# A change to a kernel

A Trainium2 kernel in Tile for eight cores. Each change is traced through the code before it is run; then its result is given, and at the end why.

## The inputs

From the reference program:

~~~python
D_MODEL = 1024
BATCH = 1
SEQ = 256
DEPTH = 2
CTX_LEN = 256
GRID_W = 64
HEAD_DIM = 64
ROPE_BASE = 10000.0
Q_BLOCK = 128
EPS = 1e-6
N_MOD = 9
N_BRANCH = 4
BRANCH_W = D_MODEL // 2
A_Q_HEADS = BRANCH_W // HEAD_DIM
A_KV_HEADS = 2
A_GROUP = A_Q_HEADS // A_KV_HEADS
B_CH = BRANCH_W
CONV_W = 31
C_HEADS = BRANCH_W // (2 * HEAD_DIM)
C_V_DIM = 2 * HEAD_DIM
D_GROUPS = 4
D_GROUP_CH = BRANCH_W // D_GROUPS
D_FF = 256 * ((8 * D_MODEL // 3 + 255) // 256)
ATTN_SCALE = HEAD_DIM ** -0.5
IN_SIZES = (A_Q_HEADS * HEAD_DIM, A_KV_HEADS * HEAD_DIM, A_KV_HEADS * HEAD_DIM,
            2 * B_CH,
            C_HEADS * 2 * HEAD_DIM, C_HEADS * 2 * HEAD_DIM, C_HEADS * C_V_DIM,
            D_GROUPS * D_GROUP_CH,
            N_BRANCH * D_MODEL)
IN_COLS = sum(IN_SIZES)
kernel_name = 'hybrid_prefix_dit_block'
_drawn_inputs = setup_float32
def setup_float32(seed: int = 0) -> dict:
    key = jax.random.key(0)
    ks = jax.random.split(key, 21)
    def nrm(k, shape, scale):
        return jax.random.normal(k, shape, jnp.float32) * scale
    return {
        'x': nrm(ks[0], (BATCH, SEQ, D_MODEL), 1.0),
        'c': nrm(ks[1], (BATCH, D_MODEL), 1.0),
        'ctx': nrm(ks[2], (BATCH, CTX_LEN, D_MODEL), 1.0),
        'c_ctx': nrm(ks[3], (D_MODEL,), 1.0),
        'ada_w': nrm(ks[4], (DEPTH, D_MODEL, N_MOD * D_MODEL), 0.5 * D_MODEL ** -0.5),
        'ada_b': nrm(ks[5], (DEPTH, N_MOD * D_MODEL), 0.01),
        'norm_g': 1.0 + nrm(ks[6], (DEPTH, 3, D_MODEL), 0.02),
        'ffn_w1': nrm(ks[7], (DEPTH, 2, D_MODEL, D_FF), D_MODEL ** -0.5),
        'ffn_w3': nrm(ks[8], (DEPTH, 2, D_MODEL, D_FF), D_MODEL ** -0.5),
        'ffn_w2': nrm(ks[9], (DEPTH, 2, D_FF, D_MODEL), D_FF ** -0.5),
        'w_in': nrm(ks[10], (DEPTH, D_MODEL, IN_COLS), D_MODEL ** -0.5),
        'qk_norm_a': 1.0 + nrm(ks[11], (DEPTH, 2, HEAD_DIM), 0.02),
        'conv_w': nrm(ks[12], (DEPTH, CONV_W, B_CH), CONV_W ** -0.5),
        'conv_b': nrm(ks[13], (DEPTH, B_CH), 0.01),
        'conv_ln_g': 1.0 + nrm(ks[14], (DEPTH, B_CH), 0.02),
        'conv_ln_b': nrm(ks[15], (DEPTH, B_CH), 0.01),
        'diff_lam': nrm(ks[16], (DEPTH, 4, HEAD_DIM), 0.1),
        'diff_subln_g': 1.0 + nrm(ks[17], (DEPTH, C_V_DIM), 0.02),
        'w_branch': nrm(ks[18], (DEPTH, N_BRANCH, BRANCH_W, D_MODEL), BRANCH_W ** -0.5),
        'w_out': nrm(ks[19], (DEPTH, D_MODEL, D_MODEL), D_MODEL ** -0.5),
        'final_g': 1.0 + nrm(ks[20], (D_MODEL,), 0.02),
    }
def setup_float32(seed=0):
    import zlib
    import numpy as np
    out = dict(_drawn_inputs(seed))
    spreads = {}
    factors = {'ada_b': 3.831,
     'norm_g': 6.366,
     'qk_norm_a': 8.0,
     'conv_b': 30.493,
     'conv_ln_g': 31.728,
     'conv_ln_b': 60.013,
     'diff_lam': 3.535,
     'diff_subln_g': 27.154,
     'final_g': 8.793}
    for name, (base, spread) in spreads.items():
        noise = np.random.default_rng([zlib.crc32(name.encode()), seed]).standard_normal(out[name].shape)
        drawn = base * np.exp(spread * noise) if base else spread * noise
        out[name] = jnp.asarray(drawn.astype(out[name].dtype))
    for name, factor in factors.items():
        out[name] = (out[name] * factor).astype(out[name].dtype)
    return out
def setup_inputs():
    return {k: jnp.asarray(v).astype(jnp.bfloat16) for k, v in setup_float32(0).items()}
~~~

## The kernel

This version passes the check below. Parts that the changes do not touch are left out, as marked.

~~~python
import math
import ml_dtypes
import numpy as np
import concourse.bass as bass
from concourse import mybir
from concourse.kernels.custom_comms import mesh
AF = mybir.ActivationFunctionType
OP = mybir.AluOpType
AX = mybir.AxisListType
BF = mybir.dt.bfloat16
F16 = mybir.dt.float16
F32 = mybir.dt.float32
I32 = mybir.dt.int32
SYNC = mybir.DependencyInfo(mybir.DependencyClass.Sync, mybir.DependencyReason.DATA)
RG = [list(range(8))]
EIGHT = ("core_a", "core_b", "hbm")
EPS = 1e-6
class _Event:
    def __init__(self):
        self.done, self.t = False, 0.0
    def set(self, t):
        self.done, self.t = True, t
class _Thread:
    def __init__(self, gen, prio, t):
        self.gen, self.prio, self.t = gen, prio, t
        self.need, self.end, self.last = None, _Event(), None
class _Order:
    BANKS = 7
    def __init__(self):
        self.free = {"P": 0.0, "A": 0.0, "V": 0.0, "G": 0.0}
        self.threads, self.cur = [], None
        self.banks = [0.0] * self.BANKS
    def spawn(self, gen, prio=None):
        th = _Thread(gen, self.cur.prio if prio is None else prio, self.cur.t if self.cur else 0.0)
        self._step(th)
        if not th.end.done:
            self.threads.append(th)
        return th.end
    def _step(self, th):
        old, self.cur = self.cur, th
        try:
            th.need = next(th.gen)
        except StopIteration:
            th.end.set(th.t)
        self.cur = old
    def cost(self, e, d):
        th = self.cur
        st = max(th.t + (0.17 if th.last == "P" != e else 0.0), self.free[e])
        self.free[e] = st + d
        th.t, th.last = st + d + (0.0 if e == "P" else 0.13), e
    def fill(self, gap):
        n = int(min(gap, 4.0) / 0.27)
        for _ in range(n):
            self.keep_warm()
        self.free["P"] += 0.27 * n
    def run(self):
        while self.threads:
            best = None
            for th in self.threads:
                n = th.need
                if isinstance(n, _Event):
                    if not n.done:
                        continue
                    st = max(th.t, n.t)
                elif n == "bank":
                    if len(self.banks) <= (0 if th.prio < 3 else 2):
                        continue
                    st = max(th.t, min(self.banks))
                else:
                    st = max(th.t + (0.17 if th.last == "P" != n else 0.0), self.free[n])
                k = (st + 0.02 * th.prio, th.prio)
                if best is None or k < best[0]:
                    best = (k, th, st)
            assert best is not None, [(t.prio, t.need) for t in self.threads]
            _, th, st = best
            if th.need == "P" and st - self.free["P"] > 0.8:
                self.fill(st - self.free["P"] - 0.4)
            if isinstance(th.need, _Event):
                th.t = st
            elif th.need == "bank":
                self.banks.remove(min(self.banks))
                th.t = st
            self._step(th)
            if th.end.done:
                self.threads.remove(th)
class _Eng:
    def __init__(self, order, key, eng, base, per):
        self.o, self.k, self.e, self.base, self.per = order, key, eng, base, per
    def __getattr__(self, name):
        fn = getattr(self.e, name)
        def call(*a, **kw):
            yield self.k
            fn(*a, **kw)
            n = max([int(np.prod(x.shape[1:])) for x in a if hasattr(x, "shape")])
            self.o.cost(self.k, self.base + self.per * n)
        return call
def input_shard_spec():
    return {
        "x": (None, EIGHT, None),
        "c": (None, EIGHT),
# ... lines 101 to 112 left out
def _tables():
    c16 = np.zeros((128, 4, 128), np.float16)
    c16[:, 0] = np.eye(128)
    c16[:, 1] = 1.0 / 1024
    for b in range(2):
        c16[b * 64:(b + 1) * 64, 2, b * 64:(b + 1) * 64] = 1.0 / 64
        for q in range(4):
            for j in range(16):
                m = b * 64 + q * 16 + j
                if q % 2 == 0:
                    c16[m + 16, 3, m] = -1.0
                else:
                    c16[m - 16, 3, m] = 1.0
    t = np.arange(256)
    row, col = (t // 64).astype(np.float32), (t % 64).astype(np.float32)
    inv = (10000.0 ** (-np.arange(0, 32, 2, dtype=np.float32) / 32)).astype(np.float32)
    ar, ac = row[:, None] * inv, col[:, None] * inv
    ang = np.concatenate([ar, ar, ac, ac], -1).astype(np.float32)
    cs = np.stack([np.tile(np.cos(ang).T, (2, 1)), np.tile(np.sin(ang).T, (2, 1))], 1).astype(np.float32)
    i = np.arange(128)
    a = 2 * np.pi * (np.outer(i, i) % 128) / 128
    C, S = np.cos(a) / np.sqrt(128), np.sin(a) / np.sqrt(128)
    dc = np.zeros((128, 2, 128))
    for half in range(2):
        dc[:, half, :64] = C[:, half * 64:half * 64 + 64]
        dc[:, half, 64:] = S[:, half * 64:half * 64 + 64]
    a = 2 * np.pi * (np.outer(t, t) % 256) / 256
    dt_ = np.stack([np.cos(a) / 16, -np.sin(a) / 16])
    dt_ = dt_.reshape(2, 2, 128, 256).transpose(2, 0, 1, 3)
    return c16, cs, dc.astype(np.float16), np.ascontiguousarray(dt_).astype(np.float16)
def kernel(tc, ins, outs):
    nc = tc.nc
    out = outs[0]
    pid = nc.partition_id()
    c16n, csn, dcn, dtn = _tables()
    c16_d = nc.inline_tensor(c16n, name="tab_c16")
    cs_d = nc.inline_tensor(csn, name="tab_cs")
    dc_d = nc.inline_tensor(dcn, name="tab_dc")
    dt_d = nc.inline_tensor(dtn, name="tab_dt")
    ep = np.ones((2, 2, 256), np.float32)
    hi = np.float32(EPS).astype(ml_dtypes.bfloat16)
    ep[0, 0], ep[1, 0] = np.float32(hi), np.float32(EPS) - np.float32(hi)
    ep_d = nc.inline_tensor(ep.astype(ml_dtypes.bfloat16), name="tab_eps")
    import contextlib
    es = contextlib.ExitStack()
    with es:
        cst = es.enter_context(tc.sbuf_pool(name="cst", bufs=1))
        wff = es.enter_context(tc.sbuf_pool(name="wff", bufs=2))
        wad = es.enter_context(tc.sbuf_pool(name="wad", bufs=2))
        wmx = es.enter_context(tc.sbuf_pool(name="wmx", bufs=2))
        act = es.enter_context(tc.sbuf_pool(name="act", bufs=2))
        psp = es.enter_context(tc.psum_pool(name="psp", bufs=7))
        pswarm = es.enter_context(tc.psum_pool(name="pswarm", bufs=1))
        order = _Order()
        spawn, cost = order.spawn, order.cost
        V = _Eng(order, "V", nc.vector, 0.07, 0.00104)
        A = _Eng(order, "A", nc.scalar, 0.14, 0.00064)
        warm = pswarm.tile([128, 512], F32, name="warm")
        def keep_warm():
            nc.tensor.matmul(warm[:], ident, c16[:].rearrange("p a f -> p (a f)"), start=True, stop=True)
        order.keep_warm = keep_warm
        def bank():
            return psp.tile([128, 512], F32, name="ps")
        def ps():
            yield "bank"
            return bank()
        def rel(n=1):
            order.banks += [order.cur.t] * n
        def mm(o, lhsT, rhs, quarter=False, half=False, **kw):
            nc.tensor.matmul(o, lhsT, rhs, **kw)
            n = int(np.prod(rhs.shape[1:]))
            cost("P", max(n / 1950.0, 0.03) / (4 if quarter else 2 if half else 1))
        def wait(t):
            order.cur.t += t
            return
            yield
        dma = nc.sync.dma_start
        chain = []
        def wdma(out, in_, depth=3):
            i = nc.sync.dma_start(out=out, in_=in_)
            if len(chain) >= depth:
                tc.add_manual_dep(i.ins, chain[-depth].ins.name, SYNC, reason="weight pacing")
            chain.append(i)
        def bc(v):
            return v.unsqueeze(2).broadcast_to([128, 8, 32])
        def b3(ap):
            return ap.rearrange("p (c t) -> p c t", t=32)
        ccol = cst.tile([128, 2], BF, name="ccol")
        nc.scalar.dma_start(out=ccol[:, 0:1], in_=ins["c"].rearrange("o p -> p o"))
        nc.scalar.dma_start(out=ccol[:, 1:2], in_=ins["c_ctx"].rearrange("(p o) -> p o", o=1))
        seed = cst.tile([128, 1], F32, name="seed")
        nc.vector.memset(seed[:], 0.0)
        nc.scalar.activation(seed[:], seed[:], AF.Tanh)
        c16 = cst.tile([128, 4, 128], F16, name="c16")
        ident, ones, blk, prot = (c16[:, i, :] for i in range(4))
        ada = {}
        def load_ada(l, j):
            t = wad.tile([128, 3072], BF, name="ada")
            for a in range(3):
                o = j * 3072 + a * 1024
                wdma(out=t[:, a * 1024:(a + 1) * 1024], in_=ins["ada_w"][l, :, o:o + 1024], depth=4 if not l and not j else 3)
            ada[l, j] = t
        load_ada(0, 0)
        xin = act.tile([64, 1024], BF, name="xin", tag="gt1", bufs=1)
# ... lines 217 to 219 left out
        pA = cst.tile([128, 128], BF, name="pA")
        pB = cst.tile([128, 128], BF, name="pB")
# ... lines 222 to 225 left out
        eps2 = cst.tile([2, 2, 256], BF, name="eps2")
# ... lines 227 to 229 left out
        def one_small():
            if small:
                small.pop(0)()
        def load_ffn(l, i):
            w13 = wff.tile([128, 8, 2, 352], BF, name="w13")
            w2 = wff.tile([128, 3, 1024], BF, name="w2")
# ... lines 236 to 247 left out
        def sm(**kw):
            small.append(lambda: dma(**kw))
# ... lines 250 to 259 left out
        dl = act.tile([128, 2, 4, 64], BF, name="dl", tag="gt0", bufs=1)
        sm(out=dl[:], in_=ins["diff_lam"].rearrange("a b f -> (a b f)").unsqueeze(0).broadcast_to([128, 512]).rearrange("p (a b f) -> p a b f", a=2, b=4))
        load_ada(0, 1)
        cs = cst.tile([128, 2, 256], F32, name="cs")
        sm(out=cs[:], in_=cs_d[:])
        csh = cst.tile([128, 2, 128], F32, name="csh")
        sm(out=csh[:], in_=cs_d[:, :, bass.ds((pid % 2) * 128, 128)])
        dct = cst.tile([128, 128], F16, name="dct")
        sm(out=dct[:], in_=dc_d[:, bass.ds(pid % 2, 1), :].rearrange("p a f -> p (a f)"))
        dtt = cst.tile([128, 2, 2, 256], F16, name="dtt")
        sm(out=dtt[:], in_=dt_d[:])
        cb = cst.tile([1, 2, 64], BF, name="cb")
        sm(out=cb[:], in_=ins["conv_b"].rearrange("(o l) f -> o l f", o=1))
        mixw = {}
        def load_mix(l):
            w = wmx.tile([128, 8, 1344], BF, name="win")
            s = ins["w_in"][l].rearrange("(k p) f -> p k f", p=128)
            o = 0
            def part(start, n):
                nonlocal o
                for k in range(0, 8, 512 // n):
                    ks = slice(k, k + 512 // n)
                    wdma(out=w[:, ks, o:o + n], in_=s[:, ks, bass.ds(start, n)])
                one_small()
                one_small()
                o += n
# ... lines 286 to 295 left out
                part(pid * 128 + 3840 + n * 1024, 128)
            wb = ins["w_branch"][l][:, :, bass.ds(pid * 128, 128)]
            aa = wmx.tile([128, 8, 128], BF, name="waa")
            bb = wmx.tile([128, 8, 128], BF, name="wbb")
            dd = wmx.tile([128, 8, 128], BF, name="wdd")
            cc = wmx.tile([128, 4, 128], BF, name="wcc")
            for t, n in ((bb, 1), (dd, 3), (aa, 0)):
                for h in range(2):
                    wdma(out=t[h * 64:h * 64 + 64], in_=wb[n].rearrange("(r p) f -> p r f", p=64))
            wdma(out=cc[:], in_=wb[2].rearrange("(r p) f -> p r f", p=128))
            wo = wmx.tile([128, 1024], BF, name="wo")
            wdma(out=wo[:], in_=ins["w_out"][l])
            mixw[l] = (w, aa, bb, cc, dd, wo)
        load_mix(0)
        while small:
            one_small()
        PAR, MOD, NT, KV, DG, LAM, SG, hgb, yps, EV = {}, {}, {}, {}, {}, {}, {}, {}, {}, {}
        H = {s: cst.tile([128, 256], F32, name=f"h{s}") for s in (0, 1)}
        sil = cst.tile([128, 2], F32, name="silc")
        sc4 = cst.tile([128, 2, 2], F16, name="sc4")
        parT = cst.tile([128, 128], F32, name="parT")
        par2 = cst.tile([128, 128], F32, name="par2")
        GQ = cst.tile([128, 2], F32, name="gq")
        for s in (0, 1):
            yps[s] = cst.tile([128, 288], F16, name=f"yp{s}")
            nc.gpsimd.memset(yps[s][:], 0.0)
        def setup_a():
            yield from A.activation(sil[:], ccol[:], AF.Tanh, scale=0.5)
            yield from V.scalar_tensor_tensor(sil[:], sil[:], 1.0, ccol[:], OP.add, OP.mult)
            yield from V.tensor_scalar(sil[:], sil[:], 0.5, None, OP.mult)
            yield from V.tensor_copy(sc4[:, :, 0], sil[:])
            yield from V.tensor_tensor(sc4[:, :, 1], sil[:], sc4[:, :, 0], OP.subtract)
        def setup_x():
            p = yield from ps()
            yield "P"
            for k in range(8):
                mm(p[:, k * 64:(k + 1) * 64], xin[:, k * 128:(k + 1) * 128], ident[0:64, 0:64], start=True, stop=True)
            for s in (1, 0):
                yield from V.tensor_copy(b3(H[s][:]), p[:].rearrange("p (c t) -> p c t", t=64)[:, :, s * 32:s * 32 + 32])
            rel()
            p = yield from ps()
            EV["x"].set(order.cur.t)
            yield "P"
            mm(p[:, 0:128], pA[:], ident, start=True, stop=True)
            yield from V.tensor_copy(parT[:], p[:, 0:128])
            rel()
        def setup_b():
            p = yield from ps()
            yield "P"
            mm(p[:, 0:128], pB[:], ident, start=True, stop=True)
            yield from V.tensor_copy(par2[:], p[:, 0:128])
            rel()
            yield from V.tensor_scalar(GQ[:], par2[:, 72:74], 0.375, None, OP.mult)
        def lambdas(l):
            li = 0.8 - 0.6 * math.exp(-0.3 * l)
            pr = act.tile([128, 2, 64], F32, name="lpr", tag="t5h", bufs=6)
            dlv = dl[:, l].rearrange("p (a b) f -> p a b f", b=2)
            yield from V.tensor_tensor(pr[:], dlv[:, :, 0, :], dlv[:, :, 1, :], OP.mult)
            sm_ = act.tile([128, 2], F32, name="lsm")
            yield from V.tensor_reduce(sm_[:], pr[:], AX.X, OP.add)
            ex = act.tile([128, 2], F32, name="lex")
            yield from A.activation(ex[:], sm_[:], AF.Exp)
            lam = cst.tile([128, 1], F32, name=f"lam{l}")
            yield from V.tensor_tensor(lam[:], ex[:, 1:2], ex[:, 0:1], OP.subtract)
            yield from V.tensor_scalar(lam[:], lam[:], -li, None, OP.add)
            LAM[l] = lam
        def mix_consts(l):
            li = 0.8 - 0.6 * math.exp(-0.3 * l)
            sg = cst.tile([128, 1], F32, name=f"sg{l}")
            yield from V.tensor_scalar(sg[:], par2[:, 74 + l:75 + l], 1.0 - li, None, OP.mult)
            SG[l] = sg
            hg = cst.tile([64, 2], F32, name=f"hg{l}")
            for a in range(2):
                yield from V.tensor_scalar(hg[:, a:a + 1], par2[0:64, 78 + 2 * a + l:79 + 2 * a + l], 0.5, None, OP.mult)
            hgb[l] = hg
            dg = act.tile([128, 16, 64], F16, name="dg", bufs=1)
            idt = act.tile([128, 64], F16, name="idt", bufs=1)
            yield from V.tensor_tensor(idt[:], ident[:, 0:64], ident[:, 64:128], OP.add)
            for j in range(0, 16, 4):
                yield from V.scalar_tensor_tensor(
                    dg[:, j:j + 4], idt[:].unsqueeze(1).broadcast_to([128, 4, 64]), 0.5,
                    par2[:, 82 + 16 * l + j:86 + 16 * l + j].unsqueeze(2).broadcast_to([128, 4, 64]), OP.mult, OP.mult)
            DG[l] = dg
        def mods(l, j):
            t = ada[l, j]
            p = yield from ps()
            yield "P"
            for i in range(24):
                mm(p[:, i * 4:i * 4 + 4], t[:, i * 128:(i + 1) * 128], sc4[:].rearrange("p a b -> p (a b)"),
                   start=True, stop=True)
            mine = act.tile([128, 48], F32, name="mmine")
            yield from V.tensor_reduce(mine[:], p[:, 0:96].rearrange("p (f b) -> p f b", b=2), AX.X, OP.add)
            rel()
            ev = act.tile([128, 8, 48], F32, name="mev", bufs=1)
            mesh.tile_mesh_allgather_device(tc, ev[:], mine[:], "R p f -> S p R f", replica_groups=RG, stream="m")
            yield from wait(1.9 if (l, j) == (0, 0) else 5.5)
            red = act.tile([128, 3, 8, 2], F32, name="mred")
            yield from V.tensor_reduce(red[:].rearrange("p a b c -> p (a b c)"), ev[:].rearrange("p r f -> p f r"), AX.X, OP.add)
            bsrc = (parT if l == 0 else par2)[:, j * 24:(j + 1) * 24].rearrange("p (a b) -> p a b", b=8)
            m = cst.tile([128, 2, 3, 8], F32, name=f"mod{l}{j}")
            g = parT[:, 72 + (l * 3 + j) * 8:80 + (l * 3 + j) * 8]
            for s in (1, 0):
                yield from V.tensor_tensor(m[:, s], red[:, :, :, s], bsrc, OP.add)
                yield from V.scalar_tensor_tensor(m[:, s, 1, :], m[:, s, 1, :], 1.0, g, OP.add, OP.mult)
            yield from V.tensor_scalar(m[:, :, 2, :], m[:, :, 2, :], 0.5 if j == 1 else 0.25, None, OP.mult)
            MOD[l, j] = m
        def rsqrt(v, P, N, tag, bufs):
            y = act.tile([P, N], F32, name="rqa", tag=tag, bufs=bufs)
            yield from V.tensor_scalar(y[:].bitcast(I32), v.bitcast(I32), -0.5, 1597463007.0, OP.mult, OP.add)
            a = act.tile([P, N], F32, name="rqt", tag=tag, bufs=bufs)
            yield from V.tensor_tensor(a[:], y[:], y[:], OP.mult)
            yield from V.tensor_tensor(a[:], a[:], v, OP.mult)
            q = act.tile([P, N], F32, name="rqb", tag=tag, bufs=bufs)
            yield from V.scalar_tensor_tensor(q[:], a[:], -10.0 / 3, a[:], OP.add, OP.mult)
            yield from V.scalar_tensor_tensor(q[:], q[:], 5.0, y[:], OP.add, OP.mult)
            return q
        def rstd_of(h):
            sq = act.tile([128, 256], BF, name="nsq", tag="t5h", bufs=6)
            yield from A.activation(sq[:], h[:], AF.Square)
            p = yield from ps()
            yield "P"
            for k in range(8):
                mm(p[:, 0:32], ones, sq[:, k * 32:(k + 1) * 32], start=(k == 0), stop=False)
            mm(p[:, 0:32], eps2[:, 0, 0:128], eps2[:, 1, 0:32], start=False, stop=True)
            r = yield from rsqrt(p[:, 0:32], 128, 32, "rq32", 8)
            rel()
            return r
        def norm_ag(s, l, j):
            order.cur.prio = 0.2 * s if (l, j) != (0, 0) else 0.2 - 0.2 * s
            h = H[s]
            r = spawn(rstd_of_ev(h, rs_ := []))
            ha = act.tile([128, 256], F32, name="nha", tag="t1k", bufs=10)
            if (l, j) == (0, 0):
                yield r
                rsb = rs_[0][:].unsqueeze(1).broadcast_to([128, 8, 32])
                yield from V.scalar_tensor_tensor(b3(ha[:]), b3(h[:]), 0.375, rsb, OP.mult, OP.mult)
                yield EV["mod", l, j]
                m = MOD[l, j]
                yield from V.tensor_tensor(b3(ha[:]), b3(ha[:]), bc(m[:, s, 1, :]), OP.mult)
            else:
                yield EV["mod", l, j]
                m = MOD[l, j]
                yield from V.scalar_tensor_tensor(b3(ha[:]), b3(h[:]), 0.375, bc(m[:, s, 1, :]), OP.mult, OP.mult)
                yield r
                rsb = rs_[0][:].unsqueeze(1).broadcast_to([128, 8, 32])
                yield from V.tensor_tensor(b3(ha[:]), b3(ha[:]), rsb, OP.mult)
            n16 = act.tile([128, 256], F16, name="n16")
            yield from V.tensor_tensor(b3(n16[:]), b3(ha[:]), bc(m[:, s, 0, :]), OP.add)
            nt = act.tile([128, 8, 256], F16, name=f"nt{s}", bufs=1)
            mesh.tile_mesh_allgather_device(tc, nt[:], n16[:], "R p f -> S p R f", replica_groups=RG, stream=f"s{s}")
            NT[s] = nt[:].rearrange("p r (c t) -> p r c t", t=32)
            yield from wait(3.4)
            order.cur.prio = 1.2 if s == 0 else (1.0 if (l, j) in ((0, 0), (0, 1)) else 2.0)
        def rstd_of_ev(h, box):
            box.append((yield from rstd_of(h)))
        def half_add(s, send, i, p):
            rc = act.tile([128, 8, 128], F16, name=f"rc{s}", tag="ye", bufs=4)
            mesh.tile_mesh_alltoall_device(tc, rc[:], send[:], replica_groups=RG, stream=f"{'st'[i]}{s}")
            order.cur.prio = 0.2 * s
            yield from wait(2.6)
            yield "P"
            o = slice(i * 128, i * 128 + 128)
            for r in range(8):
                mm(p[:, o], ident, rc[:, r, :], start=(r == 0), stop=(r == 7))
            yield from V.tensor_tensor(H[s][:, o], H[s][:, o], p[:, o], OP.add)
        def evac1(send, p, d, s, l, j):
            o = send[:].rearrange("p s (c t) -> p c s t", t=32)[:, d % 4]
            i = p[:, (d % 2) * 256:(d % 2) * 256 + 256].rearrange("p (s t) -> p s t", t=32)
            g = MOD[l, j][:, s, 2, d:d + 1]
            if d % 2 == 0:
                yield from A.activation(o, i, AF.Copy, scale=g)
            else:
                yield from V.tensor_scalar(o, i, g, None, OP.mult)
        def evac2(send, p, d, s, l, j):
            e = spawn(evac1(send, p, d, s, l, j))
            yield from evac1(send, p, d + 1, s, l, j)
            yield e
            rel()
        def send_add(s, l, j, chunk, what):
            halves = []
            pr = []
            def finish(i, ends, send):
                for e in ends:
                    yield e
                if i:
                    EV[what, s, l, j // 2].set(order.cur.t)
                if not pr:
                    pr.append((yield from ps()))
                yield from half_add(s, send, i, pr[0])
            for i in range(2):
                send = act.tile([128, 8, 128], F16, name=f"sd{i}{s}", bufs=1)
# ... lines 487 to 497 left out
        MS = (128, 128, 96)
        def ffn(s, l, i):
# ... lines 500 to 502 left out
            hh = act.tile([128, 3, 256], F16, name=f"hh{s}", bufs=1)
            def post(m, p):
                M = MS[m]
                st = act.tile([128, 256], F32, name="fsil", tag="t1k", bufs=10)
                yield from A.activation(st[0:M], p[0:M, 0:256], AF.Tanh, scale=0.5)
                yield from V.scalar_tensor_tensor(st[0:M], st[0:M], 1.0, p[0:M, 0:256], OP.add, OP.mult)
                yield from V.tensor_tensor(hh[0:M, m, :], st[0:M], p[0:M, 256:512], OP.mult)
                rel()
            ends = []
            for m in range(3):
                M = MS[m]
# ... lines 514 to 522 left out
            def chunk(p, c, d):
                for m in range(3):
                    M = MS[m]
                    mm(p[:, c * 256:(c + 1) * 256], w2[0:M, m, d * 128:d * 128 + 128], hh[0:M, m, :],
                       start=(m == 0), stop=(m == 2))
            yield from send_add(s, l, 2 * i, chunk, "ffn")
        OA, OVA, OVC, OQA, OQC, OKC, OD, OG = 0, 128, 192, 320, 448, 576, 704, 832
        def conv_part(s, l, Y):
# ... lines 531 to 536 left out
            th = act.tile([64, 256], F32, name="cth", tag="t1k", bufs=10)
# ... lines 538 to 550 left out
            st = act.tile([128, 2, 2], F32, name="cst2", bufs=2)
            yc = act.tile([128, 128], F32, name="cyc", bufs=2)
            jk = act.tile([128, 64], F16, name="cjk", bufs=2)
# ... lines 554 to 556 left out
            ev = act.tile([128, 8, 4], F32, name="cev", bufs=2)
            mesh.tile_mesh_allgather_device(tc, ev[:], st[:].rearrange("p a t -> p (a t)"), "R p f -> S p R f", replica_groups=RG, stream="c")
            yield from A.copy(yc[:], p[:, 0:128])
            rel()
            yield from wait(3.0)
            s4 = act.tile([128, 2, 2], F32, name="cs4")
            yield from V.tensor_reduce(s4[:].rearrange("p a t -> p (a t)"), ev[:].rearrange("p r f -> p f r"), AX.X, OP.add)
            yield from V.tensor_scalar(s4[:], s4[:], 1.0 / 512, None, OP.mult)
            var = act.tile([128, 2], F32, name="cvar")
            yield from V.tensor_tensor(var[:], s4[:, 0, :], s4[:, 0, :], OP.mult)
            yield from V.tensor_tensor(var[:], s4[:, 1, :], var[:], OP.subtract)
            yield from V.tensor_scalar(var[:], var[:], 0.0, EPS, OP.max, OP.add)
            rs = yield from rsqrt(var[:], 128, 2, "rqc", 8)
            yield from V.tensor_scalar(rs[:], rs[:], 0.375, None, OP.mult)
            nm = act.tile([128, 2], F32, name="cnm")
            yield from V.scalar_tensor_tensor(nm[:], s4[:, 0, :], -1.0, rs[:], OP.mult, OP.mult)
            xn = act.tile([128, 2, 64], F16, name="cxn")
# ... lines 574 to 579 left out
            th2 = act.tile([64, 256], F32, name="cth2", tag="t1k", bufs=10)
            u = act.tile([64, 256], F32, name="cu", tag="t1k", bufs=10)
# ... lines 582 to 587 left out
        def split(dst, src, lo):
            yield from A.copy(dst[0], src)
            if lo:
                yield from V.tensor_tensor(dst[1], src, dst[0], OP.subtract)
        def rope(src, n, cst_, lo, tag):
            hi = act.tile([128, n], F16, name="rhi" + tag, tag="t5h", bufs=6)
            p2 = yield from ps()
            yield from A.copy(hi[:], src)
            yield "P"
            mm(p2[:, 0:n], prot, hi[:], start=True, stop=not lo)
            if lo:
                lw = act.tile([128, n], F16, name="rlo" + tag, tag="t5h", bufs=6)
# ... lines 600 to 602 left out
            t1 = act.tile([128, n], F32, name="rt1" + tag, tag="t1k", bufs=10)
            t2 = act.tile([128, n], F32, name="rt2" + tag, tag="t1k", bufs=10)
            yield from V.tensor_tensor(t1[:], src, cst_[:, 0, :], OP.mult)
            yield from V.tensor_tensor(t2[:], p2[:, 0:n], cst_[:, 1, :], OP.mult)
            rel()
            return t1, t2
        def kv_tiles(l):
            if l not in KV:
                ka = act.tile([64, 512], F16, name="ka", bufs=1)
                kc = act.tile([128, 2, 512], F16, name="kc", bufs=1)
                v = act.tile([128, 4, 192], F16, name="v", bufs=1)
                KV[l] = (ka, kc, v)
            return KV[l]
        def values(s, l):
            w = mixw[l][0]
# ... lines 618 to 620 left out
            for t in range(2):
                yield "P"
                for k in range(8):
                    for q in range(4):
                        mm(p[q * 32:q * 32 + 32, t * 192:(t + 1) * 192], nt[:, t * 4 + q, k, :],
                           w[:, k, OVA:OVA + 192], quarter=True, start=(k == 0), stop=(k == 7), tile_position=(0, q * 32))
            yield from A.copy(v[:, 2 * s:2 * s + 2, :].rearrange("p a f -> p (a f)"), p[:, 0:384])
            rel()
        def gqa_qk(s, l, queries, box):
# ... lines 630 to 637 left out
            sq = act.tile([128, 256], BF, name="qsq", tag="t5h", bufs=6)
# ... lines 639 to 642 left out
            mm(p2[:, 0:256], eps2[:, 0, 0:128], eps2[:, 1, :], start=False, stop=True)
            rs = yield from rsqrt(p2[:, 0:256], 128, 256, "t1k", 10)
            rel()
            yield EV["const", l]
            gq = GQ[:, l:l + 1]
            if queries:
                qa = act.tile([64, 256], F16, name=f"qa{s}", bufs=1)
                box["qa"] = qa
            if s == 0:
                qn = act.tile([128, 256], F32, name="qn", tag="t1k", bufs=10)
# ... lines 653 to 656 left out
                yield from V.tensor_tensor(qa[:], t1[0:64], t2[0:64], OP.add)
            else:
                yield from V.scalar_tensor_tensor(ka[:, so:so + 256], p[64:128, 0:256], gq[64:128], rs[64:128], OP.mult, OP.mult)
                if queries:
# ... lines 661 to 681 left out
        def diff_q(s, l, box):
# ... lines 683 to 685 left out
            qc = act.tile([128, 2, 128], F16, name=f"qc{s}", bufs=1)
# ... lines 687 to 701 left out
        def fourier(s, l, Y):
# ... lines 703 to 708 left out
            z = act.tile([128, 256], F16, name="dz", tag="t5h", bufs=6)
# ... lines 710 to 715 left out
            uv = act.tile([128, 2, 128], F16, name="duv", tag="t5h", bufs=6)
            yield from A.copy(uv[:].rearrange("p a f -> p (a f)"), p[:, 0:256])
            rel()
            p = yield from ps()
            yield "P"
            for half in range(2):
                n = 0
                for t in range(2):
                    for a in range(2):
                        mm(p[half * 64:half * 64 + 64, 0:128], uv[:, t, a * 64:(a + 1) * 64],
                           dtt[:, a, t, half * 128:half * 128 + 128], start=(n == 0), stop=(n == 3))
                        n += 1
            yield from A.copy(Y[0][:, 128:256], p[:, 0:128])
            rel()
        def gates(s, l, gt):
            w = mixw[l][0]
            nt = NT[s]
            for n in range(0, 4, 2):
                p = yield from ps()
                for a in range(2):
                    yield "P"
                    for k in range(8):
                        o = OG + (n + a) * 128
                        mm(p[:, a * 256:(a + 1) * 256], w[:, k, o:o + 128], nt[:, :, k, :], start=(k == 0), stop=(k == 7))
                yield from A.activation(gt[:, n:n + 2, :].rearrange("p a f -> p (a f)"), p[:], AF.Tanh, scale=0.5)
                rel()
        def softmax(p, nk):
            mx = act.tile([128, 1], F32, name="smx", bufs=6)
            yield from V.tensor_reduce(mx[:], p, AX.X, OP.max)
            yield from V.tensor_scalar(mx[:], mx[:], -0.125, None, OP.mult)
            e = act.tile([128, nk], F16, name=f"sme{nk}", bufs=4 if nk == 512 else 3)
            sm_ = act.tile([128, 1], F32, name="sms", bufs=6)
            yield from A.activation(e[:, 0:nk], p, AF.Exp, scale=0.125, bias=mx[:], accum_out=sm_[:])
            yield from V.reciprocal(sm_[:], sm_[:])
            return e, sm_
        def diag(sc, k=None):
            d = act.tile([128, 128], F16, name="sdg", bufs=6)
            yield from V.tensor_scalar(d[:], ident, sc, k, OP.mult, *([OP.mult] if k else []))
            return d
        def attend_c(s, l, box, Y):
            qc = box["qc"]
            _, kc, v = KV[l]
            k0 = 0 if s == 0 else 256
            nk = 512 - k0
            nt_ = nk // 128
            lo = l == 0
            got = {}
            def one(a):
                ap = slice(a * 64, a * 64 + 64)
                p = yield from ps()
                yield "P"
                terms = [(0, 0), (1, 0), (0, 1)] if lo else [(0, 0)]
                for i, (x, y) in enumerate(terms):
                    mm(p[:, 0:nk], qc[ap, x, :], kc[ap, y, k0:512], start=(i == 0), stop=(i == len(terms) - 1))
                e, sm_ = yield from softmax(p[:, 0:nk], nk)
                rel()
                if a == 1:
                    yield EV["const", l]
# ... lines 774 to 784 left out
            pt = act.tile([128, nk], F16, name=f"spt{s}", bufs=3)
            yield from A.copy(pt[:, 0:nk], p[:, 0:nk])
            rel()
            p = yield from ps()
# ... lines 789 to 791 left out
            sq = act.tile([128, 128], F32, name="osq", tag="t5h", bufs=6)
            ms = act.tile([128, 1], F32, name="oms")
            yield from A.activation(sq[:], p[:, 0:128], AF.Square, accum_out=ms[:])
            o16 = act.tile([128, 128], F16, name="o16")
            yield from A.copy(o16[:], p[:, 0:128])
            rel()
            yield from V.tensor_scalar(ms[:], ms[:], 1.0 / 128, EPS, OP.mult, OP.add)
            rs = yield from rsqrt(ms[:], 128, 1, "rq1", 8)
            d = yield from diag(rs[:], 0.375)
            p = yield from ps()
# ... lines 802 to 805 left out
        def attend_a(s, l, box, Y, a):
            qa = box["qa"]
            ka, _, v = KV[l]
            k0 = 0 if s == 0 else 256
            nk = 512 - k0
            nt_ = nk // 128
            p = yield from ps()
            yield "P"
            mm(p[:, 0:nk], qa[:, a * 128:a * 128 + 128], ka[:, k0:512], start=True, stop=True)
            e, sm_ = yield from softmax(p[:, 0:nk], nk)
            rel()
            d = yield from diag(sm_[:])
# ... lines 818 to 822 left out
            pt = act.tile([128, nk], F16, name=f"spt{s}", bufs=3)
            yield from A.copy(pt[:, 0:nk], p[:, 0:nk])
            rel()
            po = yield from ps()
# ... lines 827 to 832 left out
        def gather(s, Y, i):
            ye = act.tile([128, 8, 256], F16, name="ye", tag="ye", bufs=4)
            mesh.tile_mesh_allgather_device(tc, ye[:], Y[i][:], "R p f -> S p R f", replica_groups=RG, stream=f"{'es'[i]}{s}")
            yield from wait(3.2)
            return ye
        def packed(ps2, o, w, ye, c):
            for r in range(8):
                for a in range(2):
                    h = slice(a * 64, a * 64 + 64)
                    mm(ps2[a][:, o:o + 128], w[h, r, :], ye[h, r, c:c + 128], half=True, start=(r == 0), stop=(r == 7))
        def gate(g, gt, n, a, p):
            t = slice(a * 128, a * 128 + 128)
            yield from V.scalar_tensor_tensor(g[:, :, t], gt[:, n:n + 2, t], 1.0, p[:, 0:256].rearrange("p (n t) -> p n t", n=2), OP.add, OP.mult)
            rel()
        def early(s, l, Y, gt, ga, box):
# ... lines 848 to 853 left out
            g = act.tile([128, 2, 256], F16, name="mge", bufs=2)
# ... lines 855 to 857 left out
            e = act.tile([128, 256], F16, name="mgs", bufs=2)
            yield from V.tensor_tensor(e[:], g[:, 0, :], g[:, 1, :], OP.add)
            box["early"] = e
        def merge(s, l, Y, gt, ev, ga, box):
            _, aa, _, cc, _, wo = mixw[l]
            ye = yield from gather(s, Y, 1)
            g = act.tile([128, 2, 256], F16, name="mg", bufs=2)
# ... lines 865 to 876 left out
            mg = act.tile([128, 256], F16, name="mgo")
# ... lines 878 to 881 left out
            def chunk(p, c, d):
                mm(p[:, c * 256:(c + 1) * 256], wo[:, d * 128:d * 128 + 128], mg[:], start=True, stop=True)
            yield from send_add(s, l, 1, chunk, "merge")
        def mix(s, l):
            Y = [act.tile([128, 256], F16, name=f"Y{i}{s}", bufs=1) for i in range(2)]
            gt = act.tile([128, 4, 256], F16, name=f"gt{s}", bufs=1)
            box = {}
            q = s == 0 or l == 0
            b = 3.5 if s else 1.5
            lead = 1
            parts = [spawn(gqa_qk(s, l, q, box), lead), spawn(diff_k(s, l), lead)]
# ... lines 893 to 895 left out
            if q:
                cv = spawn(conv_part(s, l, Y), 1.3 if s == 0 else b + 1)
                fo = spawn(fourier(s, l, Y), b + 1)
                ga = spawn(gates(s, l, gt), b + 4)
                def after():
                    yield cv
                    yield fo
                    yield from early(s, l, Y, gt, ga, box)
                ea = spawn(after(), b + 1)
            for e in parts:
                yield e
            EV["kv", s, l].set(order.cur.t)
            if not q:
                return
            yield EV["kv", 1, l]
            at = [spawn(attend_c(s, l, box, Y), b)]
            at += [spawn(attend_a(s, l, box, Y, a), b) for a in range(2)]
            for e in at:
                yield e
            order.cur.prio = 1 + s
            yield from merge(s, l, Y, gt, ea, ga, box)
        EV["x"] = _Event()
# ... lines 918 to 926 left out
        def final():
            h = H[0]
            ha = act.tile([128, 256], F32, name="nha", tag="t1k", bufs=10)
# ... lines 930 to 932 left out
            n16 = act.tile([128, 256], F16, name="n16")
# ... lines 934 to 937 left out
                q = c // 2
                mm(p[q * 32:q * 32 + 32, (c % 2) * 128:(c % 2) * 128 + 128], n16[:, c * 32:(c + 1) * 32], ident,
                   start=True, stop=True, tile_position=(0, q * 32))
            ob = act.tile([128, 256], BF, name="ob", tag="n16")
            yield from V.tensor_copy(ob[:], p[:, 0:256])
            rel()
            oe = act.tile([128, 8, 256], BF, name="oe", tag="ye", bufs=4)
            mesh.tile_mesh_allgather_device(tc, oe[:], ob[:], "R p f -> S p R f", replica_groups=RG, stream="s0")
            for q in range(4):
                (nc.sync if q % 2 == 0 else nc.scalar).dma_start(
                    out=out[0].rearrange("(r t) (q d) -> q t r d", t=32, q=4)[q], in_=oe[q * 32:q * 32 + 32])
        def stream(s):
            yield EV["x"]
            for l in range(2):
                yield from norm_ag(s, l, 0)
                yield from ffn(s, l, 0)
                yield from norm_ag(s, l, 1)
                yield from mix(s, l)
                if s and l:
                    return
                yield from norm_ag(s, l, 2)
                yield from ffn(s, l, 1)
            yield from final()
        def mod_thread():
            def go(l, j):
                yield from mods(l, j)
                EV["mod", l, j].set(order.cur.t)
            yield from wait(10.5)
            yield from go(0, 1)
            order.cur.prio = 3
            yield from setup_b()
            yield from lambdas(0)
            yield from lambdas(1)
            yield from mix_consts(0)
            EV["const", 0].set(order.cur.t)
            yield EV["ffn", 0, 0, 0]
            load_ada(0, 2)
            load_ffn(0, 1)
            load_ada(1, 0)
            yield from wait(16.0)
            yield from go(0, 2)
            load_ffn(1, 0)
            load_ada(1, 1)
            load_mix(1)
            yield EV["merge", 1, 0, 0]
            yield from go(1, 0)
            load_ada(1, 2)
            yield EV["ffn", 0, 0, 1]
            load_ffn(1, 1)
            yield from go(1, 1)
            yield EV["merge", 0, 0, 0]
            yield from mix_consts(1)
            EV["const", 1].set(order.cur.t)
            yield EV["ffn", 1, 1, 0]
            yield from go(1, 2)
        def start():
            yield from setup_a()
            spawn(setup_x())
            yield from mods(0, 0)
            EV["mod", 0, 0].set(order.cur.t)
            spawn(mod_thread(), 0)
        E = mybir.EngineType
        with tc.manual_schedule(engines={E.PE, E.DVE, E.Activation}):
            th = spawn(start(), 0)
            spawn(stream(1), 1)
            spawn(stream(0), 1.2)
            order.run()
            print('SIM', order.free)
        assert th.done
~~~

## The check

Each version is built for the chip and then run in the instruction-level simulator with its race detector on. The run must end, and the outputs must be finite and agree with the reference within bounds. A version can fail by a data race, a semaphore race, a deadlock, NaN or inf, wrong values, a read of memory that it has not written, or a refusal by the build. The simulator fills memory that was never written with NaN and refuses most reads of bytes that still belong to an earlier tile. Tile gives a tile its slot at its first write; tiles of one tag take their slots in the order in which the code first writes them, while other ready work may be reordered; a deadlock over slots is found when the kernel is built.

## Change 1, to the kernel above

~~~diff
--- before.py
+++ after.py
@@ -28,7 +28,7 @@
     BANKS = 7
     def __init__(self):
         self.free = {"P": 0.0, "A": 0.0, "V": 0.0, "G": 0.0}
-        self.threads, self.cur = [], None
+        self.threads, self.cur, self.cols = [], None, {}
         self.banks = [0.0] * self.BANKS
     def spawn(self, gen, prio=None):
         th = _Thread(gen, self.cur.prio if prio is None else prio, self.cur.t if self.cur else 0.0)
@@ -43,16 +43,27 @@
         except StopIteration:
             th.end.set(th.t)
         self.cur = old
+    TICK = 3.413
+    def columns(self, n, weight=1.0):
+        t0 = t = max(self.cur.t, self.free["P"])
+        while n > 0.5:
+            k = int(t / self.TICK)
+            busy = self.cols.get(k - 1, 0) >= 3060
+            rate = 1200.0 if not busy else 2400.0 if self.cols.get(k - 2, 0) < 3060 else 1950.0
+            m = min(n, max(1.0, ((k + 1) * self.TICK - t) * rate))
+            self.cols[k] = self.cols.get(k, 0) + m * weight
+            n -= m
+            t += m / rate
+        return t - t0
     def cost(self, e, d):
         th = self.cur
         st = max(th.t + (0.17 if th.last == "P" != e else 0.0), self.free[e])
         self.free[e] = st + d
         th.t, th.last = st + d + (0.0 if e == "P" else 0.13), e
     def fill(self, gap):
-        n = int(min(gap, 4.0) / 0.27)
-        for _ in range(n):
+        end = self.free["P"] + min(gap, 4.0)
+        while self.free["P"] + 0.3 < end:
             self.keep_warm()
-        self.free["P"] += 0.27 * n
     def run(self):
         while self.threads:
             best = None
@@ -170,6 +181,9 @@
         warm = pswarm.tile([128, 512], F32, name="warm")
         def keep_warm():
             nc.tensor.matmul(warm[:], ident, c16[:].rearrange("p a f -> p (a f)"), start=True, stop=True)
+            t, order.cur = order.cur, _Thread(None, 0, 0.0)
+            cost("P", order.columns(512))
+            order.cur = t
         order.keep_warm = keep_warm
         def bank():
             return psp.tile([128, 512], F32, name="ps")
@@ -180,8 +194,8 @@
             order.banks += [order.cur.t] * n
         def mm(o, lhsT, rhs, quarter=False, half=False, **kw):
             nc.tensor.matmul(o, lhsT, rhs, **kw)
-            n = int(np.prod(rhs.shape[1:]))
-            cost("P", max(n / 1950.0, 0.03) / (4 if quarter else 2 if half else 1))
+            n = max(int(np.prod(rhs.shape[1:])), 32) / (4 if quarter else 2 if half else 1)
+            cost("P", order.columns(n, lhsT.shape[0] / 128.0))
         def wait(t):
             order.cur.t += t
             return
@@ -320,12 +334,14 @@
             yps[s] = cst.tile([128, 288], F16, name=f"yp{s}")
             nc.gpsimd.memset(yps[s][:], 0.0)
         def setup_a():
+            yield from wait(2.6)
             yield from A.activation(sil[:], ccol[:], AF.Tanh, scale=0.5)
             yield from V.scalar_tensor_tensor(sil[:], sil[:], 1.0, ccol[:], OP.add, OP.mult)
             yield from V.tensor_scalar(sil[:], sil[:], 0.5, None, OP.mult)
             yield from V.tensor_copy(sc4[:, :, 0], sil[:])
             yield from V.tensor_tensor(sc4[:, :, 1], sil[:], sc4[:, :, 0], OP.subtract)
         def setup_x():
+            order.cur.t = 5.1
             p = yield from ps()
             yield "P"
             for k in range(8):
@@ -378,18 +394,19 @@
             DG[l] = dg
         def mods(l, j):
             t = ada[l, j]
+            order.cur.t = max(order.cur.t, 4.6)
             p = yield from ps()
             yield "P"
             for i in range(24):
                 mm(p[:, i * 4:i * 4 + 4], t[:, i * 128:(i + 1) * 128], sc4[:].rearrange("p a b -> p (a b)"),
                    start=True, stop=True)
-            mine = act.tile([128, 48], F32, name="mmine")
+            mine = act.tile([128, 48], F32, name="mmine", bufs=1)
             yield from V.tensor_reduce(mine[:], p[:, 0:96].rearrange("p (f b) -> p f b", b=2), AX.X, OP.add)
             rel()
             ev = act.tile([128, 8, 48], F32, name="mev", bufs=1)
             mesh.tile_mesh_allgather_device(tc, ev[:], mine[:], "R p f -> S p R f", replica_groups=RG, stream="m")
             yield from wait(1.9 if (l, j) == (0, 0) else 5.5)
-            red = act.tile([128, 3, 8, 2], F32, name="mred")
+            red = act.tile([128, 3, 8, 2], F32, name="mred", bufs=1)
             yield from V.tensor_reduce(red[:].rearrange("p a b c -> p (a b c)"), ev[:].rearrange("p r f -> p f r"), AX.X, OP.add)
             bsrc = (parT if l == 0 else par2)[:, j * 24:(j + 1) * 24].rearrange("p (a b) -> p a b", b=8)
             m = cst.tile([128, 2, 3, 8], F32, name=f"mod{l}{j}")
@@ -417,7 +434,7 @@
             for k in range(8):
                 mm(p[:, 0:32], ones, sq[:, k * 32:(k + 1) * 32], start=(k == 0), stop=False)
             mm(p[:, 0:32], eps2[:, 0, 0:128], eps2[:, 1, 0:32], start=False, stop=True)
-            r = yield from rsqrt(p[:, 0:32], 128, 32, "rq32", 8)
+            r = yield from rsqrt(p[:, 0:32], 128, 32, "rq32", 6)
             rel()
             return r
         def norm_ag(s, l, j):
@@ -743,7 +760,7 @@
             mx = act.tile([128, 1], F32, name="smx", bufs=6)
             yield from V.tensor_reduce(mx[:], p, AX.X, OP.max)
             yield from V.tensor_scalar(mx[:], mx[:], -0.125, None, OP.mult)
-            e = act.tile([128, nk], F16, name=f"sme{nk}", bufs=4 if nk == 512 else 3)
+            e = act.tile([128, nk], F16, name=f"sme{nk}", bufs=4)
             sm_ = act.tile([128, 1], F32, name="sms", bufs=6)
             yield from A.activation(e[:, 0:nk], p, AF.Exp, scale=0.125, bias=mx[:], accum_out=sm_[:])
             yield from V.reciprocal(sm_[:], sm_[:])
@@ -962,9 +979,10 @@
             def go(l, j):
                 yield from mods(l, j)
                 EV["mod", l, j].set(order.cur.t)
-            yield from wait(10.5)
+            yield from wait(8.0)
             yield from go(0, 1)
             order.cur.prio = 3
+            order.cur.t = max(order.cur.t, 31.0)
             yield from setup_b()
             yield from lambdas(0)
             yield from lambdas(1)
~~~

### Trace

1. Diff in order.
 - `_Order.__init__`: adds `self.cols = {}`, a Python dict.
 - `TICK`, `columns`: a host-side model of PE time; no device object.
 - `fill`: loops `keep_warm()` until the modelled PE clock reaches `end`.
 - `keep_warm`: same matmul into `warm`, then a cost under a dummy `_Thread`.
 - `mm`: the cost now comes from `columns` and `lhsT.shape[0]`.
 - `setup_a`, `setup_x`, `mods`: modelled start times 2.6, 5.1, 4.6.
 - `mods`: tags `mmine` and `mred` go from 2 slots to 1.
 - `rstd_of`: tag `rq32` goes from 8 slots to 6.
 - `softmax`: tag `sme256` goes from 3 slots to 4.
 - `mod_thread`: wait 10.5 becomes 8.0; modelled time is raised to 31.0 before `setup_b`.

2. Does the new Python run and end? In `columns`, `self.cur.t` is read. From `mm` the caller is a generator inside `_step`, so `cur` is its thread. From `fill`, `run` is between steps and `cur` is None; `keep_warm` installs `_Thread(None, 0, 0.0)` before calling `columns`, then restores None. In `cost` the dummy has `last` None, so `th.last == "P" != e` is false and `st` is `free["P"]`.
 First trip with 512 columns, t = 0: k = 0, `cols.get(-1, 0)` is 0, rate 1200, room 3.413*1200 = 4095, m = 512, and 0.427 is returned. A later warm trip returns 512/2400 = 0.213. Near a tick edge m is at least min(n, 1), so n falls. `fill` therefore advances by at least 0.21 a trip, and at most about 20 matmuls are emitted for a 4.0 gap. It ends.

3. Are the shapes available? `lhsT` is always an access pattern: `w[h, r, :]` gives 64 partitions, `eps2[:, 0, 0:128]` gives 2, `ident` gives 128. `.shape` was already used on `rhs`. No operand of a matmul changes. This closes.

4. Do extra warm matmuls harm PSUM? `warm` is one 512-fp32 tile, exactly one 2 KiB bank, in `pswarm` with `bufs=1`; `psp` takes seven banks. The Trainium skill's PSUM page limits `first_mm` clearing to the output's own bank and quadrants, so no accumulation group in `psp` loses bits. Nothing printed reads `warm`. Its operand is all of `c16`, 4*128 = 512 columns, which the unchanged warm matmul also reads; the tile framework orders it after the load. No race follows.

5. Space. Bytes per partition: `mmine` 48*4 = 192 saved, `mred` 3*8*2*4 = 192 saved, `rq32` 2*32*4 = 256 saved, 640 in all. `sme256` adds 256*2 = 512. The total falls by 128 bytes.

6. Can one `mmine` slot block? Calls of `mods` are sequential: `start` runs (0,0) to its end, then spawns `mod_thread`, which runs (0,1), (0,2), (1,0), (1,1), (1,2) one at a time. The second `mine` write is a DVE reduce after the first call's `red` reduce, which needs `ev`, which needs the allgather that read the first `mine`. That remote exchange does not need the second `mine` on any core, since all cores issue the same order. `mred` has its last reader, the second `tensor_tensor` of the s loop, before the next call's reduce on the same DVE order. Both close on that sequence.

7. Can six `rq32` slots block? Each `rsqrt` first writes three tiles: `rqa`, `rqt`, `rqb`. Only the returned `rqb` outlives the call, until `ha` reads `rsb`. A stream starts its next norm only after that read, so there are at most two users at once, 3 + 3 = 6. For a free-slot pool this suffices.
 Under strict rotation, call n+2 would reuse the slots of call n, which matters only if one stream holds its `rqb` while the other makes two calls. Candidates are waits on mod events. At (0,0) each stream makes one call. For (0,2), stream 0 follows through (0,1) then (0,2), and `go(0,2)` comes from `mod_thread` after `EV["ffn", 0, 0, 0]` plus 16 and 5.5, within the mix phase. For (1,1), release follows `EV["ffn", 0, 0, 1]`; stream 1 would have to compute its (1,1) rstd before stream 0's (0,2) one, over a full phase ahead. The two share PE with near-equal work, so this is unlikely. No printed line shows it happening.

8. Does the delay to 31.0 collide with `dl`? `dl` uses tag `gt0` with one slot, later taken by `gt0` in `mix(0, 0)`. If the ACT write of `gt` came before the lambdas' Exp, ACT would wait on DVE reads of `dl` in `lambdas(1)`, which sit behind `lambdas(0)`'s wait on that Exp: a cycle. So the question is order.
 Estimated model times: mod (0,0) near 8, norm gather +3.4, so ffn starts near 13. Per stream: 3 blocks * 8 * 2 * 256 = 12288 columns plus 24*256 = 6144, so 18432; two streams are 36864, about 19 at 1950 columns per unit. Stream 0 ends near 32, then the exchange 2.6 and the norm gather 3.4, and `gates` runs at priority 5.5 after projections, past 40. `lambdas` starts at 31 plus a few short DVE ops. Key `st + 0.02 * prio` is nearly time order, so priority 3 adds only 0.06 to the key; a thread of priority 3 also gets a bank only while more than two are free. The lambdas precede `gates`. `xin` under `gt1` is read in `setup_x`, far earlier.

9. Can a consumer meet missing constants? `GQ` is read after `yield EV["const", l]` in `gqa_qk`; `attend_c` yields it too when `a == 1`. `GQ` and `DG` are tracked tiles, and the event keeps Python order right. The corresponding line of `conv_part` is left out and cannot be checked. `par2` for `bsrc` is used only with l = 1, long after `setup_b`.

10. `sme256` at four slots only loosens stream 1's attention. `attend_c` has two calls and `attend_a` two, four `e` tiles per mix, so all four now fit at once.

11. Remaining hazard: the changed model reorders PE, DVE and ACT, and other tags (`t1k` 10, `t5h` 6, `spt` 3) stay tight. Their full use passes through left-out lines, so no cycle can be shown. Banks stay counted: `ps` removes one and `rel` adds it back.

12. Weighing: no arithmetic changes and synchronisation stays automatic, so values, races and space should hold. The riskiest new access is `rqb` in six slots, closed by one live result per stream plus a three-tile call; next is `dl` against `gt0`, closed by the time order. If it fails, a slot deadlock at build is the likely form. The forecast is a pass.

Verdict before the run: it passes the check (chance of passing: 77 in 100).

### Result

The version passed the check.

## Why change 1 passed

A near version deadlocked:

~~~text
concourse.bass_interp.DeadlockException: Deadlock detected!
Tile ada_1581 (needed by I-1582, InstDMACopy from kernel.py::206) is waiting for a slot of tag 'ada' (without tag= or offset=, a tile's tag is its name) of pool 'wad' (bufs=2); all of that tag's slots are held by ada_857, ada_874.
Tile sme256_1037 (needed by I-1049, InstActivation from kernel.py::104) is waiting for a slot of tag 'sme256' (without tag= or offset=, a tile's tag is its name) of pool 'act' (bufs=3); all of that tag's slots are held by sme256_1013, sme256_1018, sme256_1034.
If the tiles on a line above must be live at the same time, raise bufs= for their tag or give some of them another tag.
[cut]
~~~

From that version to this one:

~~~diff
--- before.py
+++ after.py
@@ -401,5 +401,5 @@
                 mm(p[:, i * 4:i * 4 + 4], t[:, i * 128:(i + 1) * 128], sc4[:].rearrange("p a b -> p (a b)"),
                    start=True, stop=True)
-            mine = act.tile([128, 48], F32, name="mmine")
+            mine = act.tile([128, 48], F32, name="mmine", bufs=1)
             yield from V.tensor_reduce(mine[:], p[:, 0:96].rearrange("p (f b) -> p f b", b=2), AX.X, OP.add)
             rel()
@@ -407,5 +407,5 @@
             mesh.tile_mesh_allgather_device(tc, ev[:], mine[:], "R p f -> S p R f", replica_groups=RG, stream="m")
             yield from wait(1.9 if (l, j) == (0, 0) else 5.5)
-            red = act.tile([128, 3, 8, 2], F32, name="mred")
+            red = act.tile([128, 3, 8, 2], F32, name="mred", bufs=1)
             yield from V.tensor_reduce(red[:].rearrange("p a b c -> p (a b c)"), ev[:].rearrange("p r f -> p f r"), AX.X, OP.add)
             bsrc = (parT if l == 0 else par2)[:, j * 24:(j + 1) * 24].rearrange("p (a b) -> p a b", b=8)
@@ -435,5 +435,5 @@
                 mm(p[:, 0:32], ones, sq[:, k * 32:(k + 1) * 32], start=(k == 0), stop=False)
             mm(p[:, 0:32], eps2[:, 0, 0:128], eps2[:, 1, 0:32], start=False, stop=True)
-            r = yield from rsqrt(p[:, 0:32], 128, 32, "rq32", 8)
+            r = yield from rsqrt(p[:, 0:32], 128, 32, "rq32", 6)
             rel()
             return r
@@ -761,5 +761,5 @@
             yield from V.tensor_reduce(mx[:], p, AX.X, OP.max)
             yield from V.tensor_scalar(mx[:], mx[:], -0.125, None, OP.mult)
-            e = act.tile([128, nk], F16, name=f"sme{nk}", bufs=4 if nk == 512 else 3)
+            e = act.tile([128, nk], F16, name=f"sme{nk}", bufs=4)
             sm_ = act.tile([128, 1], F32, name="sms", bufs=6)
             yield from A.activation(e[:, 0:nk], p, AF.Exp, scale=0.125, bias=mx[:], accum_out=sm_[:])
~~~

The tag that the message names for an activation is `sme256`, and it is the only tag to which the repair adds a slot; the other three changed lines take slots away. `softmax` first writes `e` in `A.activation(e[:, 0:nk], p, AF.Exp, ...)`, and `nk` is 256 only for stream 1. In `mix(1, 0)`, `attend_c` makes one `e` in each call of `one(a)`, two by its head slices (the spawning lines are left out), and two `attend_a` threads make one each: four tiles. In `mix(1, 1)`, `q` is false and `if not q: return` comes before attention. Four tiles are thus made in the whole kernel, and with `bufs=4` no Exp on this tag waits for a slot.

The near version had `bufs=4 if nk == 512 else 3`. Its message shows the fourth tile: `sme256_1037`, needed by the activation I-1049, waits while `sme256_1013`, `sme256_1018` and `sme256_1034` hold all three slots. Under the fixed engine order, the release of a held tile likely needs work queued behind that Exp; the message names no such pair. The `ada_1581` line is likely a follow-on, as modulation matmuls wait in the same stalled queues.

The kernel before the change also had three slots and passed: its older cost model issued another order, in which a slot was likely freed before the fourth Exp. That an Exp waits until a slot is free is stated by the message.

On a chip. No chip run of this version is shown, and a pass in the simulator leaves that open.

The trace in hindsight. Step 10 decides it: four `e` tiles per mix, so "all four now fit at once". It stops short of two facts: the tag has no other user in the kernel, since `mix(1, 1)` returns early, and three slots under the new issue order deadlock, as the near version shows. Step 12 ranked `rqb` and `dl` as the riskiest places and left out `sme256`, so the pass was foreseen without weighing the hazard that really threatened it. The result settles the doubts of steps 7, 8 and 11 for this build: no slot deadlock arose. Step 8's times rest on estimates and left-out `ffn` lines; step 10's two calls of `one` rest on left-out `attend_c` lines.

To carry over. When a change to a cost model reorders manually scheduled engines, count for each small tag the tiles written before the first release; a tag with as many slots as tiles in the whole kernel cannot block under any order.
